# A change to a kernel

A Trainium2 kernel in raw Bass. Each change is traced through the code before it is run; then its result is given, and at the end why.

## The inputs

From the reference program:

~~~python
D_MODEL = 1024
BATCH = 1
SEQ = 512
DEPTH = 1
MEM_LEN = 256
HEAD_DIM = 64
CONV_CH = D_MODEL // 4
ATTN_HEADS = (3 * D_MODEL // 4) // HEAD_DIM
ATTN_WIDTH = ATTN_HEADS * HEAD_DIM
MIX_WIDTH = CONV_CH + ATTN_WIDTH
IN_WIDTH = 2 * CONV_CH + 3 * ATTN_WIDTH
CONV_KERNEL = 31
DILATED_BRANCHES = ((128, 1), (512, 4), (2048, 16))
ROPE_THETA = 10000.0
MEM_HEADS = 4
MEM_HEAD_DIM = D_MODEL // MEM_HEADS
N_GROUPS = 4
EXPERTS_PER_GROUP = 8
N_EXPERTS = N_GROUPS * EXPERTS_PER_GROUP
TOP_K = 2
EXPERT_FF = D_MODEL // 2
DISPATCH_BLOCK = 256
NORM_EPS = 1e-6
LN_EPS = 1e-5
N_HEADS_ATTN = 8
D_ATTN = N_HEADS_ATTN * HEAD_DIM
Q_BLOCK = 128
D_SSM = D_MODEL // 2
SSM_GROUP = 16
N_SSM_GROUPS = D_SSM // SSM_GROUP
SSM_STATE = 64
DT_MIN = 1e-3
DT_MAX = 1e-1
N_EXPERT_GROUPS = 4
N_EXPERTS_2 = N_EXPERT_GROUPS * EXPERTS_PER_GROUP
D_EXPERT = D_MODEL // 4
D_IN_PROJ = 3 * D_ATTN + N_HEADS_ATTN + D_SSM + 2 * D_MODEL
EPS = 1e-6
NEG_INF = -1e30
_drawn_inputs = setup_inputs
def setup_inputs(seed=0):
    out = dict(first_inputs(seed))
    for name, value in second_inputs(seed + 1).items():
        if name != "x":
            out[name + "_2"] = value
    return out
def setup_inputs(seed=0):
    import zlib
    import numpy as np
    out = dict(_drawn_inputs(seed))
    spreads = {}
    factors = {'xattn_norm_g': 4.065,
     'mem_norm_g': 3.891,
     'b_router': 5.224,
     'norm_mix_g_2': 3.472,
     'q_norm_g_2': 8.0,
     'k_norm_g_2': 6.496,
     'ssm_A_re_2': 64.0,
     'ssm_B_re_2': 3.155,
     'ssm_B_im_2': 3.254,
     'b_router_group_2': 28.421,
     'b_router_expert_2': 17.942,
     'b_group': 3.398,
     'norm_ffn_g_2': 5.241}
    for name, (base, spread) in spreads.items():
        noise = np.random.default_rng([zlib.crc32(name.encode()), seed]).standard_normal(out[name].shape)
        drawn = base * np.exp(spread * noise) if base else spread * noise
        out[name] = __import__('jax').numpy.asarray(drawn.astype(out[name].dtype))
    for name, factor in factors.items():
        out[name] = (out[name] * factor).astype(out[name].dtype)
    return out
~~~

## The kernel

This version passes the check below. Parts that the changes do not touch are left out, as marked.

~~~python
import math
from contextlib import ExitStack
import numpy as np
import concourse.bass as bass
from concourse import mybir
P = 128
F32 = mybir.dt.float32
I32 = mybir.dt.int32
ACT = mybir.ActivationFunctionType
ALU = mybir.AluOpType
AX = mybir.AxisListType.X
D = 1024
SEQ = 512
T = SEQ // P
# ... lines 15 to 23 left out
NE = 32
# ... lines 25 to 33 left out
SS = 16
# ... lines 35 to 38 left out
RING = 4
EXPERT_RING = 6
WORK = 12288
# ... lines 42 to 76 left out
def shared_semaphores():
# ... lines 78 to 127 left out
    for what, family, first, n in (("lt", "sp_exp", 3, T), ("lsum", "k_done", 4, T), ("rowtok", "sp_ang", 1, 1),
# ... lines 129 to 146 left out
def recycled_semaphores():
# ... lines 148 to 152 left out
    earlier = ("raw_ready", "rot_c_ready", "swap_used", "rotated", "conv_tap", "conv_turned", "conv_done",
               "ctok_in", "ln_done", "ln_sig", "angles", "ln_var", "ln_rstd", "sines", "swapped_0", "zeros", "zeroed",
               "halves_set", "a1_norm_act", "id_in", "mem_in", "sp_ra", "sp_sin", "x5_max", "x5_norm",
               "g_ready", "gt_turned", "gt_out", "ks_ready", "sp_done", "tab_sin", "g_late")
# ... lines 157 to 160 left out
def build(nc, a, out):
    es = ExitStack()
    with es:
# ... lines 164 to 166 left out
        def S(name):
            name = RECYCLED.get(name, name)
            name = SHARED.get(name, (name, 0))[0]
            if name not in sems:
                sems[name] = es.enter_context(nc.semaphore(name))
            return sems[name]
        def since(name):
            return SHARED.get(name, (name, 0))[1]
        ps = es.enter_context(nc.psum_tensor("ps", [P, 8, 512], F32))
        ring = sb("ring", [P, EXPERT_RING, KD * 512])
        spare = ring[:, RING:EXPERT_RING, :].rearrange("p a n -> p (a n)")
# ... lines 178 to 181 left out
        work = sb("work", [P, WORK])
# ... lines 183 to 186 left out
        junk2 = spare[:, 0:D]
# ... lines 188 to 193 left out
        class Area:
            def __init__(self, start=0):
                self.at = start
            def take(self, *shape):
                n = int(np.prod(shape))
                v = work[:, self.at:self.at + n]
# ... lines 200 to 208 left out
        def end_stage(name, eng):
            stage_n[name] += 1
            eng.drain().then_inc(S("stage_done"), 1)
            eng.wait_ge(S("stage_done"), 3 * stage_n[name])
        def pass_stage(name, eng):
            stage_n[name] += 1
            eng.drain().then_inc(S("stage_done"), 1)
# ... lines 216 to 276 left out
        def load_part(sp, part):
            for i, (nm, w, c0, c1) in enumerate(chunks):
# ... lines 279 to 294 left out
                elif nm[0] == "h":
                    sp.dma_start(place_of(nm).rearrange("p (a n) -> p a n", n=256),
                                 Hm[:, 8 * hf:8 * hf + 8, :].rearrange("p i (c n) -> p (i c) n", c=2)[:, :, 32:288]
# ... lines 298 to 357 left out
        ctok = spare[:, 1024:2048].rearrange("p (t n) -> p t n", t=T)
        big1 = spare[:, 2048:4156]
        cpad = big1[:, 0:1084].rearrange("p (c n) -> p c n", c=2)
        cacc = big1[:, 1084:2108].rearrange("p (c n) -> p c n", c=2)
        mask1 = spare[:, 6208:6208 + 3 * P + SEQ]
        cos_t, sin_t = xn[:, 0, 0:SEQ], xn[:, 0, SEQ:D]
        raw_swapped = lambda f: work[:, 9216 + 512 * (f % 2):9728 + 512 * (f % 2)]
# ... lines 365 to 368 left out
        big2 = spare[:, 4160:6208].rearrange("p (a n) -> p a n", a=2)
        posi = spare[:, 7168:7680].bitcast(I32)
# ... lines 371 to 496 left out
        def stage1_dve(dve):
# ... lines 498 to 528 left out
            dve.drain().then_inc(S("angles"), 1)
# ... lines 530 to 625 left out
        pr1 = lambda i: (junk2 if i % 4 < 2 else work[:, WORK - D:WORK])[:, (i % 2) * 512:(i % 2) * 512 + 512]
        pT1 = lambda hp: (spare[:, 2048:6144] if hp % 2 else kept[:, 2 * T * D:3 * T * D]).rearrange(
            "p (m c q) -> p m c q", m=2, c=4)
        sq1 = lambda hp: spare[:, 7168 + 512 * (hp % 2):7680 + 512 * (hp % 2)]
        var1, rstd1, sd1 = st[:, 56:60], st[:, 60:64], st[:, 24:28]
        memx = work[:, 9216:11264].rearrange("p (m n) -> p m n", m=MT)
        memT = work[:, 9216:11264].rearrange("p (m k n) -> p m k n", m=MT, k=KD)
        def kv(u):
            at = (6144, 3072)[u // 2 % 2] + 512 * (u // 4) + 256 * (u % 2)
            return work[:, at:at + 256]
# ... lines 636 to 800 left out
                                                    scale=col("mem_g", k))
                    last.then_inc(S("m4_out"), 1)
                if i >= 5 and i % 4 == 1 and (i - 5) // 4 < KV_IN_LOOP - 1:
                    keep_kv(act, (i - 5) // 4, loop_bank)
                if i == N1 + 6:
                    keep_kv(act, KV_IN_LOOP - 1, loop_bank)
                if i >= 15 and (i - 15) % 8 == 0:
                    hp = (i - 15) // 8
                    act.wait_ge(S("a1_pv"), since("a1_pv") + hp + 1)
                    nc.scalar.activation(sq1(hp), ps[:, 6, :], ACT.Square).then_inc(S("a1_sq"), 1)
                    nc.scalar.activation(hT[:, 2 + hp, :], ps[:, 6, :], ACT.Identity, scale=col("attn_out_g", hp)).then_inc(
                        S("a1_out"), 1)
            keep_kv(act, KV_IN_LOOP, ps[:, 3, 0:256])
            nc.scalar.activation(sc[:, 0, :], col("log_dt", 0, SS), ACT.Exp).then_inc(S("sp_exp"), 1)
            end_stage("act", act)
        def attn1_pool(pool):
            for j in range(N1):
                if not by_act(j):
                    pool.wait_ge(S("a1_rden"), since("a1_rden") + j + 1)
                    nc.gpsimd.tensor_scalar(pr1(j), pr1(j), rden[:, j:j + 1], None, ALU.mult).then_inc(S("a1_norm"), 1)
            pool.wait_ge(S("nm_var"), since("nm_var") + 1)
            nc.gpsimd.tensor_tensor(rstd1, var1, halves[:, 0:T], ALU.pow).then_inc(S("nm_rstd"), 1)
        def conv_mix_pe(pe):
            for t in range(T):
                pe.wait_ge(S("nm_xn"), since("nm_xn") + t + 1)
            for k in range(2):
                for t in range(T):
                    last = nc.tensor.transpose(ps[:, 4 + k, t * P:t * P + P], ctok[:, t, k * P:k * P + P], ident[:, :])
                last.then_inc(S("nm_turned"), 1)
        def conv_mix_act(act):
            for k in range(2):
                act.wait_ge(S("nm_turned"), since("nm_turned") + k + 1)
                nc.scalar.activation(hT[:, k, :], ps[:, 4 + k, :], ACT.Identity, scale=col("conv_out_g", k)).then_inc(
                    S("m4_out"), 1)
        A5 = Area(kx_end := 5 * 2048)
        pxT = lambda h: (work[:, 0:1024] if h % 2 else big1[:, 0:1024]).rearrange("p (m q) -> p m q", m=MT)
        qx = lambda f: work[:, 512 * f:512 * f + 512] if f < 2 else work[:, 8192 + 512 * f:8704 + 512 * f]
        def mem_act(act):
            s5_scalars_act(act)
            conv_mix_act(act)
        def s5_tables_act(act):
            act.wait_ge(S("sp_tab"), 1)
            nc.scalar.activation(tab_cs, tab_cs, ACT.Sin).then_inc(S("tab_sin"), 1)
        zeros = work[:, WORK - D:WORK]
        Gm = nc.dram_tensor("ssm_g", [P, SS * PAIR], F32).ap()
        Hm = nc.dram_tensor("ssm_h", [P, SS, 2 * 288], F32).ap()
        Tm = nc.dram_tensor("ssm_t", [4, P, 4, 2, 256], F32).ap()
        Km = nc.dram_tensor("ssm_tabs", [P, 3 * SS * CH], F32).ap()
        small = work[:, 8192:9216]
        raw_bc = work[:, 5120:6144]
        B_bar = raw_bc[:, 0:512].rearrange("p (c i n) -> p c i n", c=2, n=16)
        C_raw = raw_bc[:, 512:1024].rearrange("p (c i n) -> p c i n", c=2, n=16)
        sc = small[:, 0:320].rearrange("p (a b) -> p a b", b=SS)
        pw = small[:, 320:608].rearrange("p (c e b) -> p c e b", c=2, b=SS)
        nim = small[:, 608:752].rearrange("p (e b) -> p e b", b=SS)
        prv = small[:, 752:1008].rearrange("p (c e b) -> p c e b", c=2, b=SS)
        tab_cs = work[:, 0:2 * SS * CH].rearrange("p (a s n) -> p a s n", a=2, n=CH)
        tab_r = junk2[:, :].rearrange("p (s n) -> p s n", n=CH)
        by_quad = lambda v: v.rearrange("p (f q) n -> p q f n", q=4)
        B_mask = spare[:, 7168:8192].rearrange("p (c i h n) -> p c i h n", c=2, i=SS, h=2)
        H_buf = spare[:, 3072:5376].rearrange("p (a f c e h n) -> p a f c e h n", a=2, f=2, c=2, e=9, h=2)
        H_tmp = spare[:, 5376:6528].rearrange("p (a f e n) -> p a f e n", a=4, f=2, e=9)
# ... lines 863 to 869 stand in the diff
        def pair_of(n):
            return n // 4 + 4 * (n % 4)
        def s5_scalars_act(act):
            act.wait_ge(S("sp_ra"), 1)
            nc.scalar.activation(sc[:, 3, :], sc[:, 1, :], ACT.Exp).then_inc(S("sp_exp"), 1)
            nc.scalar.activation(sc[:, 15, :], sc[:, 1, :], ACT.Exp, scale=float(STEPS)).then_inc(S("sp_exp"), 1)
            act.wait_ge(S("sp_ang"), 1)
            nc.scalar.activation(sc[:, 5:7, :], sc[:, 5:7, :], ACT.Sin).then_inc(S("sp_sin"), 1)
        def s5_scalars_dve(dve):
            def L(i):
                link("dve", dve, i)
            v = lambda i: sc[:, i, :]
            ar, ai = col("a_re", 0, SS), col("a_im", 0, SS)
            dve.wait_ge(S("sp_exp"), 1)
            L(dve.tensor_tensor(v(1), ar, v(0), ALU.mult))
            dve.sem_inc(S("sp_ra"), 1)
            L(dve.tensor_tensor(v(2), ai, v(0), ALU.mult))
            sin_cos_dve(dve, v(2), v(4), v(5), v(6), True)
            dve.sem_inc(S("sp_ang"), 1)
            dve.wait_ge(S("sp_exp"), 2)
            dve.wait_ge(S("sp_sin"), 1)
            L(dve.tensor_tensor(pw[:, 0, 1, :], v(3), v(5), ALU.mult))
            L(dve.tensor_tensor(pw[:, 1, 1, :], v(3), v(6), ALU.mult))
            L(dve.memset(pw[:, 0, 0, :], 1.0))
            L(dve.memset(pw[:, 1, 0, :], 0.0))
            L(dve.tensor_scalar(v(9), pw[:, 0, 1, :], -1.0, None, ALU.add))
            L(dve.tensor_tensor(v(11), ar, ar, ALU.mult))
            L(dve.tensor_tensor(v(12), ai, ai, ALU.mult))
            L(dve.tensor_tensor(v(11), v(11), v(12), ALU.add))
            L(dve.reciprocal(v(11), v(11)))
            L(dve.tensor_tensor(v(12), v(9), ar, ALU.mult))
            L(dve.tensor_tensor(v(13), pw[:, 1, 1, :], ai, ALU.mult))
            L(dve.tensor_tensor(v(12), v(12), v(13), ALU.add))
            L(dve.tensor_tensor(v(12), v(12), v(11), ALU.mult))
            L(dve.tensor_tensor(v(13), pw[:, 1, 1, :], ar, ALU.mult))
            L(dve.tensor_tensor(v(14), v(9), ai, ALU.mult))
            L(dve.tensor_tensor(v(13), v(13), v(14), ALU.subtract))
            L(dve.tensor_tensor(v(13), v(13), v(11), ALU.mult))
            for n in (1, 2, 4):
                tmp = junk[:, 0:4 * n * SS].rearrange("p (a e b) -> p a e b", a=4, b=SS)
                lo = [pw[:, c, 1:n + 1, :] for c in range(2)]
                by = [pw[:, c, n:n + 1, :].to_broadcast([P, n, SS]) for c in range(2)]
                L(dve.tensor_tensor(tmp[:, 0], lo[0], by[0], ALU.mult))
                L(dve.tensor_tensor(tmp[:, 1], lo[1], by[1], ALU.mult))
                L(dve.tensor_tensor(tmp[:, 2], lo[0], by[1], ALU.mult))
                L(dve.tensor_tensor(tmp[:, 3], lo[1], by[0], ALU.mult))
                L(dve.tensor_tensor(pw[:, 0, n + 1:2 * n + 1, :], tmp[:, 0], tmp[:, 1], ALU.subtract))
                L(dve.tensor_tensor(pw[:, 1, n + 1:2 * n + 1, :], tmp[:, 2], tmp[:, 3], ALU.add))
            L(dve.tensor_scalar(nim[:, :, :], pw[:, 1], -1.0, None, ALU.mult))
            for s in range(STEPS):
                L(dve.tensor_copy(prv[:, :, (s % 2) * 4 + s // 2, :], pw[:, :, STEPS - 1 - s, :]))
            dve.sem_inc(S("sp_done"), 1)
            L(dve.tensor_scalar(v(7), v(2), float(STEPS), None, ALU.mult))
            L(dve.tensor_scalar(v(4), v(7), 1.0 / TWO_PI, ROUND, ALU.mult, ALU.add))
            L(dve.tensor_scalar(v(4), v(4), -ROUND, None, ALU.add))
            for c in split_two_pi():
                L(dve.scalar_tensor_tensor(v(7), v(4), -c, v(7), ALU.mult, ALU.add))
            L(dve.tensor_scalar(v(8), v(7), 3072.0, None, ALU.add))
            L(dve.tensor_scalar(v(8), v(8), -3072.0, None, ALU.add))
            L(dve.tensor_tensor(v(16), v(7), v(8), ALU.subtract))
            full = [P, SS, CH]
            chunk = row("iota_chunk").unsqueeze(1).to_broadcast(full)
            fl = lambda w: w.rearrange("p a b -> p (a b)")
            ts = tab_cs[:, 1]
            turn = work[:, 2048:3072].rearrange("p (s n) -> p s n", n=CH)
# ... lines 935 to 939 left out
        def s5_tables_dve(dve, piece):
# ... lines 941 to 947 left out
            turn = work[:, 2048:3072].rearrange("p (s n) -> p s n", n=CH)
# ... lines 949 to 957 left out
                L(dve.tensor_scalar(fl(ts), fl(ts), -math.pi, math.pi, ALU.max, ALU.min))
                dve.sem_inc(S("sp_tab"), 1)
            else:
                dve.wait_ge(S("sp_exp"), 3)
                L(dve.tensor_copy(tab_r, v(15).unsqueeze(2).to_broadcast(full)))
                L(dve.memset(tab_r[:, :, 0:1], 0.0))
                dve.sem_inc(S("tab_sin"), 1)
        def s5_matrices_pool(pool):
            done = [0]
            def op(ins):
                ins.then_inc(S("pool_chain"), 1)
                done[0] += 1
            def settle():
                pool.wait_ge(S("pool_chain"), done[0])
            tt = nc.gpsimd.tensor_tensor
            halves = (slice(0, 64), slice(64, P))
            after_stage(pool, 2)
            pool.dma_start(raw_bc, a["ssm_bc"]).then_inc(S("bc_in"), 16)
            op(nc.gpsimd.memset(spare[:, 3072:5376], 0.0))
            op(nc.gpsimd.memset(spare[:, 7168:8192], 0.0))
            pool.wait_ge(S("sp_done"), 1)
            pool.wait_ge(S("bc_in"), 16)
            kr, ki = (sc[:, i, :].unsqueeze(2).to_broadcast([P, SS, 16]) for i in (12, 13))
            op(tt(B_tmp[:, 0], B_bar[:, 0], kr, ALU.mult))
            op(tt(B_tmp[:, 1], B_bar[:, 1], ki, ALU.mult))
            op(tt(B_tmp[:, 2], B_bar[:, 1], kr, ALU.mult))
            op(tt(B_tmp[:, 3], B_bar[:, 0], ki, ALU.mult))
            settle()
            op(tt(B_bar[:, 0], B_tmp[:, 0], B_tmp[:, 1], ALU.subtract))
            op(tt(B_bar[:, 1], B_tmp[:, 2], B_tmp[:, 3], ALU.add))
            settle()
            for c in range(2):
                for h, r in enumerate(halves):
                    op(nc.gpsimd.tensor_copy(B_mask[r, c, :, h, :], B_bar[r, c]))
            settle()
            for u in range(8):
                Q, f0 = u // 2, 2 * (u % 2)
                sh = [P, 2, 9, 16]
                cr, ci = (by_quad(C_raw[:, c])[:, Q, f0:f0 + 2, :].unsqueeze(2).to_broadcast(sh) for c in range(2))
                are, nai = (w.rearrange("p e (f q) -> p q f e", q=4)[:, Q, f0:f0 + 2, :].unsqueeze(3).to_broadcast(sh)
                            for w in (pw[:, 0], nim))
                settle()
                op(tt(H_tmp[:, 0], cr, are, ALU.mult))
                op(tt(H_tmp[:, 1], ci, nai, ALU.mult))
                op(tt(H_tmp[:, 2], cr, nai, ALU.mult))
                op(tt(H_tmp[:, 3], ci, are, ALU.mult))
                settle()
                if u >= 2:
                    pool.wait_ge(S(f"h_out{u % 2}"), 16 * (u // 2))
                for h, r in enumerate(halves):
                    op(tt(H_buf[r, u % 2, :, 0, :, h, :], H_tmp[r, 0], H_tmp[r, 1], ALU.add))
                    op(tt(H_buf[r, u % 2, :, 1, :, h, :], H_tmp[r, 2], H_tmp[r, 3], ALU.subtract))
                    if u == 0 and h == 0:
                        resnorm_pool("n5", 0, 1)
                        pool.wait_ge(S("n5_rstd"), since("n5_rstd") + 1)
                settle()
                pool.dma_start(by_quad(Hm)[:, Q, f0:f0 + 2, :],
                               spare[:, 3072 + 1152 * (u % 2):4224 + 1152 * (u % 2)].rearrange("p (f n) -> p f n", f=2)
                               ).then_inc(S(f"h_out{u % 2}"), 16)
                if 1 <= u < T:
                    resnorm_pool("n5", u, u + 1)
                if u == T:
# ... lines 1020 to 1025 stand in the diff
                Q, f0 = u // 2, 2 * (u % 2)
                op(nc.gpsimd.memset(spare[:, 3072 + 1024 * u:4096 + 1024 * u], 0.0))
                sh = [P, 2, 8, 16]
                br, bi = (by_quad(B_bar[:, c])[:, Q, f0:f0 + 2, :].unsqueeze(2).to_broadcast(sh) for c in range(2))
                are, aim = (prv[:, c].rearrange("p e (f q) -> p q f e", q=4)[:, Q, f0:f0 + 2, :].unsqueeze(3).to_broadcast(sh)
                            for c in range(2))
                settle()
                op(tt(G_tmp[:, 0], br, are, ALU.mult))
                op(tt(G_tmp[:, 1], bi, aim, ALU.mult))
                op(tt(G_tmp[:, 2], br, aim, ALU.mult))
                op(tt(G_tmp[:, 3], bi, are, ALU.mult))
                settle()
                area = spare[:, 3072 + 1024 * u:4096 + 1024 * u].rearrange("p (f c e h n) -> p f c e h n", f=2, c=2, e=8, h=2)
                for h, r in enumerate(halves):
                    op(tt(area[r, :, 0, :, h, :], G_tmp[r, 0], G_tmp[r, 1], ALU.subtract))
# ... lines 1041 to 1053 stand in the diff
                pool.dma_start(Tm[s // 2, :, :, s % 2, 32 * s:256], KS[:, :, 0:256 - 32 * s]).then_inc(S("t_out"), 16)
        def s5_late_dve(dve):
            def L(i):
                link("dve", dve, i)
            tt = dve.tensor_tensor
            dve.wait_ge(S("tab_out"), 32)
            dve.wait_ge(S("pool_chain"), since("pool_chain") + 8)
            dve.wait_ge(S("n5_turned"), since("n5_turned") + T)
            L(dve.memset(xn_flat, 0.0))
            for u in range(4, 8):
                Q, f0 = u // 2, 2 * (u % 2)
                sh = [P, 2, 8, 16]
                br, bi = (by_quad(B_bar[:, c])[:, Q, f0:f0 + 2, :].unsqueeze(2).to_broadcast(sh) for c in range(2))
                are, aim = (prv[:, c].rearrange("p e (f q) -> p q f e", q=4)[:, Q, f0:f0 + 2, :].unsqueeze(3).to_broadcast(sh)
                            for c in range(2))
                L(tt(G_tmp_late[:, 0], br, are, ALU.mult))
                L(tt(G_tmp_late[:, 1], bi, aim, ALU.mult))
                L(tt(G_tmp_late[:, 2], br, aim, ALU.mult))
                L(tt(G_tmp_late[:, 3], bi, are, ALU.mult))
                area = xn_flat[:, 1024 * (u - 4):1024 * (u - 3)].rearrange("p (f c e h n) -> p f c e h n", f=2, c=2, e=8, h=2)
                for h, r in enumerate((slice(0, 64), slice(64, P))):
                    L(tt(area[r, :, 0, :, h, :], G_tmp_late[r, 0], G_tmp_late[r, 1], ALU.subtract))
                    L(tt(area[r, :, 1, :, h, :], G_tmp_late[r, 2], G_tmp_late[r, 3], ALU.add))
                dve.sem_inc(S("g_late"), 1)
        def s5_turn_pe(pe, n):
            if n < 8:
                pe.wait_ge(S("g_ready"), n // 2 + 1)
            else:
                pe.wait_ge(S("g_late"), n // 2 - 3)
            if n:
                pe.wait_ge(S("gt_out"), n)
            for b in range(4):
                last = nc.tensor.transpose(ps[:, 6, b * P:b * P + P], G_of(n)[:, b * P:b * P + P], ident[:, :])
            last.then_inc(S("gt_turned"), 1)
            if n % 4 == 3:
                q = n // 4
                pe.wait_ge(S("hq_in"), 32 * (q + 1))
                if q:
                    pe.wait_ge(S("ks_ready"), 2 * q)
                for f in range(4):
# ... lines 1094 to 1100 stand in the diff
            act.wait_ge(S("gt_turned"), n + 1)
            nc.scalar.copy(G_of(n), ps[:, 6, :]).then_inc(S("gt_out"), 1)
            act.wait_ge(S("gt_out"), n + 1)
            act.dma_start(Gm[:, PAIR * i:PAIR * i + PAIR], G_of(n)).then_inc(S(f"g_out{n % 2}"), 16)
        def s5_kernel_dve(dve, q):
            dve.wait_ge(S("k_done"), q + 1)
            dve.tensor_copy(KS[:, q, 32:256], ps[:, 7, 32:256]).then_inc(S("ks_ready"), 1)
            dve.scalar_tensor_tensor(KS[:, q, 0:32], col("eye32", 0, 32), col("ssm_d", q), ps[:, 7, 0:32], ALU.mult,
                                     ALU.add).then_inc(S("ks_ready"), 1)
        NX = MEM_HEADS * T
        XSCALE = (D // MEM_HEADS) ** -0.5
        def xattn_pe(pe):
            pe.wait_ge(S("n5_hd"), since("n5_hd") + T)
            pe.wait_ge(S("n5_ha"), since("n5_ha") + T)
            for c in range(2):
                arrived(pe, f"w_xq{c}")
                if c == 1:
                    pe.wait_ge(S("m4_out"), since("m4_out") + 22)
                for i in range(4):
                    last = accumulate(ps[:, 4 * c + i, :], [(weight(f"w_xq{c}")[:, k, i * P:i * P + P], hT[:, k, :])
                                                            for k in range(KD)])
                    last.then_inc(S("q5_sum"), 1)
                pe.wait_ge(S("q5_sum"), since("q5_sum") + 4 * (c + 1))
                pe.sem_inc(S("w_used0"), 1)
            end_stage("pe", pe)
            for i in range(NX + 2):
                if i < NX:
                    h, t = i // T, i % T
                    if i >= 2:
                        pe.wait_ge(S("x5_probs"), since("x5_probs") + i - 1)
                    accumulate(ps[:, i % 2, 0:MEM], [(qx(2 * h + e)[:, t * P:t * P + P], kx(2 * h + e))
                                                     for e in range(2)]).then_inc(S("x5_scores"), 1)
                j = i - 2
                if j >= 0 and j % T == T - 1:
                    h = j // T
                    pe.wait_ge(S("x5_pT"), since("x5_pT") + j + 1)
                    for e in range(2):
                        if h >= 1:
                            pe.wait_ge(S("x5_out"), since("x5_out") + 2 * h - 1 + e)
                        accumulate(ps[:, 4 + e, :], [(vx(m, 2 * h + e), pxT(h)[:, m, :])
                                                     for m in range(MT)]).then_inc(S("x5_pv"), 1)
                if i < NX:
                    s5_turn_pe(pe, i)
                j = i - 1
                if 0 <= j < NX:
                    pe.wait_ge(S("x5_norm"), since("x5_norm") + j + 1)
                    if j >= 2:
                        pe.wait_ge(S("x5_pT"), since("x5_pT") + j - 1)
                    for m in range(MT):
                        last = nc.tensor.transpose(ps[:, 2 + j % 2, m * P:m * P + P], pr(j)[:, m * P:m * P + P], ident[:, :])
                    last.then_inc(S("x5_turned"), 1)
            end_stage("pe", pe)
        def xattn_act(act):
            for u in (KV_IN_LOOP + 1, KV_IN_LOOP + 2):
                keep_kv(act, u, ps[:, 4 + u % 2, 0:256])
            act.wait_ge(S("tab_out"), 32)
            for f in range(KD):
                act.wait_ge(S("q5_sum"), since("q5_sum") + f + 1)
                nc.scalar.mul(qx(f), ps[:, f, :], -XSCALE)
            end_stage("act", act)
            for i in range(NX + 2):
                if 1 <= i <= NX:
                    s5_turned_act(act, i - 1)
                if i < NX:
                    act.wait_ge(S("x5_max"), since("x5_max") + i + 1)
                    if i >= 2:
                        act.wait_ge(S("x5_turned"), since("x5_turned") + i - 1)
                    nc.scalar.activation(pr(i)[:, 0:MEM], ps[:, i % 2, 0:MEM], ACT.Exp, bias=nmax[:, i:i + 1], scale=-1.0,
                                         accum_out=den[:, i:i + 1]).then_inc(S("x5_probs"), 1)
                if i >= 2 and (i - 2) % T == T - 1:
                    h = (i - 2) // T
# ... lines 1172 to 1216 left out
        RT = work[:, 9728:WORK]
# ... lines 1218 to 1618 left out
        xg = work[:, 0:4 * D].rearrange("p (a n) -> p a n", a=4)
        xTb = work[:, 4 * D:6 * D].rearrange("p (a k s) -> p a k s", a=2, k=KD)
        yb = work[:, 6 * D:8 * D].rearrange("p (a n) -> p a n", a=4)
        gb = work[:, 8 * D:8 * D + 512].rearrange("p (a n) -> p a n", a=2)
        hb = work[:, 8 * D + 512:9 * D].rearrange("p (a n) -> p a n", a=2)
        hTb = work[:, 9 * D:9 * D + 512].rearrange("p (a c s) -> p a c s", a=2, c=2)
# ... lines 1625 to 1648 left out
        def unit_view(ff, at):
            size = KD * ff
            if at < n_extra(ff):
                start = 5632 + size * (n_extra(ff) - 1 - at)
                return work[:, start:start + size]
# ... lines 1654 to 1755 left out
                    nc.scalar.activation(gb[:, i % 2, 0:hw], ps[:, 0, 0:hw], ACT.Silu).then_inc(S(f"silu{m}"), 1)
                if i == 0:
                    n("gtab", 1)
                    nc.scalar.copy(gslot[:, 0:NE], ps[:, 7, 0:NE]).then_inc(S(f"gslot{m}"), 1)
                    n("gslot", 1)
                j = i - 1
                if j >= 0:
                    n("ysum", j + 1)
                    if j >= 4:
                        act.wait_ge(S(f"yadd{m}_{j % 4}"), since(f"yadd{m}_{j % 4}") + 16 * (j // 4))
                    nc.scalar.activation(yb[:, j % 4, :], ps[:, 6 + j % 2, :], ACT.Identity,
                                         scale=gslot[:, expert(j):expert(j) + 1]).then_inc(S(f"yready{m}"), 1)
        def moe_dve(dve, m, ff, gain):
            hw = ff // 2
            n = lambda what, v: dve.wait_ge(S(f"{what}{m}"), since(f"{what}{m}") + v)
            g0 = COLS[gain][0]
            def take_x(j):
                n("xturned", j + 1)
                if j >= 2:
                    n("up", 2 * j - 2)
                dve.tensor_tensor(xTb[:, j % 2, :, :], turned_x,
                                  cols[:, g0:g0 + KD].unsqueeze(2).to_broadcast([P, KD, P]), ALU.mult
                                  ).then_inc(S(f"xready{m}"), 1)
            late_dve(m, 0)
            take_x(0)
            for i in range(NE + 1):
                j = i - 1
                if j >= 0:
                    n("hturned", j + 1)
                    if j >= 2:
                        n("ysum", j - 1)
                    dve.tensor_copy(hTb[:, j % 2, 0:hw // P, :],
                                    ps[:, 4 + j % 2, 0:hw].rearrange("p (c s) -> p c s", s=P)).then_inc(
                        S(f"hTready{m}"), 1)
                if i == 9:
                    late_dve(m, 4)
                if i < NE:
                    n("silu", i + 1)
                    n("up", i + 1)
                    if i >= 2:
                        n("hturned", i - 1)
                    dve.tensor_tensor(hb[:, i % 2, 0:hw], gb[:, i % 2, 0:hw], ps[:, 1, 0:hw], ALU.mult).then_inc(
                        S(f"hready{m}"), 1)
                    if i % 2 == 0 and i // 2 + 1 < NE // 2:
                        take_x(i // 2 + 1)
                if i in (2, 3, 4):
                    late_dve(m, i - 1)
        def moe_pool(pool, m):
            pool.wait_ge(S(f"rowtok{m}"), since(f"rowtok{m}") + 1)
            pool.wait_ge(S(f"hmid{m}"), since(f"hmid{m}") + 16 * T)
            def gather(j):
                if j >= 4:
                    pool.wait_ge(S(f"xturned{m}"), since(f"xturned{m}") + j - 3)
                pool.indirect_dma_start(out=xg[:, j % 4, :], out_offset=None, in_=hmid,
                                        in_offset=bass.IndirectOffsetOnAxis(ap=rowtok[:, j:j + 1], axis=0),
                                        bounds_check=SEQ - 1, oob_is_err=False).then_inc(S(f"xg{m}_{j % 4}"), 16)
            for j in range(4):
                gather(j)
            pool.wait_ge(S(f"xinit{m}"), since(f"xinit{m}") + 16 * T)
            for e in range(NE):
                pool.wait_ge(S(f"yready{m}"), since(f"yready{m}") + e + 1)
                if e >= NG:
                    pool.wait_ge(S(f"yadd{m}_{e % NG}"), since(f"yadd{m}_{e % NG}") + 16 * (e // NG))
# ... lines 1819 to 1824 stand in the diff
                    over_gather(pool, m, rowtok[:, NE // 2:NE // 2 + 1])
                if e == NE - 4:
                    add_rows(pool, m, rowdst[:, NE + NOV:NE + NOV + 1], yb[:, 0, :]).then_inc(S(f"over{m}_store"), 16)
        def added(pool, m):
            for g in range(NG):
                pool.wait_ge(S(f"yadd{m}_{g}"), since(f"yadd{m}_{g}") + 16 * EG)
        def add_rows(pool, m, rows_, src):
            return pool.indirect_dma_start(out=by_half(acc(m)), out_offset=bass.IndirectOffsetOnAxis(ap=rows_, axis=0),
                                           in_=src, in_offset=None, bounds_check=2 * SEQ - 1, oob_is_err=False,
                                           compute_op=ALU.add)
        def over_gather(pool, m, tokens):
            pool.indirect_dma_start(out=xg[:, 0, :], out_offset=None, in_=hmid,
                                    in_offset=bass.IndirectOffsetOnAxis(ap=tokens, axis=0),
                                    bounds_check=SEQ - 1, oob_is_err=False).then_inc(S(f"over{m}_x"), 16)
        def unit_source(ff, kind, wa, wb, wc, e):
            if kind == "d":
                return wc[0, e].rearrange("(h i c) n -> i h (c n)", h=2, c=ff // 2 // P)
            return (wa if kind == "a" else wb)[0, e].rearrange("(p k) n -> p (k n)", p=P)
        def unit_target(ff, kind, at):
            view = unit_view(ff, at)
            return view.rearrange("p (h n) -> p h n", h=2) if kind == "d" else view
        def moe_sp(sp, m, wa, wb, wc, ff):
            def load(at, half=None):
                kind, e = UNITS[at]
                dst, src = unit_target(ff, kind, at), unit_source(ff, kind, wa, wb, wc, expert(e))
                if half is not None:
                    cut = slice(KD * ff // 2 * half, KD * ff // 2 * half + KD * ff // 2)
                    dst, src = dst[:, cut], src[:, cut]
                sp.dma_start(dst, src).then_inc(S(unit_signal(m, ff, at)), 16)
            def rows_sent(tiles):
                sp.wait_ge(S(f"n{m}_turned"), since(f"n{m}_turned") + tiles)
                sp.wait_ge(S(f"hmid{m}"), since(f"hmid{m}") + 16 * tiles)
            def x_sent(tiles):
                sp.wait_ge(S(f"xinit{m}"), since(f"xinit{m}") + 16 * tiles)
            def turned_used():
                sp.wait_ge(S(f"logits{m}"), since(f"logits{m}") + T)
            def first_gathered():
                sp.wait_ge(S(f"xg{m}_0"), since(f"xg{m}_0") + 16)
            if ff == FF1:
                sp.wait_ge(S("w_used0"), since("w_used0") + 14)
                load(1)
                load(2)
                sp.wait_ge(S("x5_pv"), since("x5_pv") + KD)
                sp.wait_ge(S("t_out"), 16 * STEPS)
                load(0)
                for b in range(2):
                    sp.wait_ge(S(f"g_out{b}"), 16 * SS // 2)
                load(3)
                load(4)
                for at in (5, 6):
                    sp.wait_ge(S("w_used0"), since("w_used0") + 10 + at)
                    load(at)
                rows_sent(2)
                load(7, 0)
                x_sent(2)
                load(8, 0)
                rows_sent(4)
                load(7, 1)
                turned_used()
                first_gathered()
                load(9)
                x_sent(4)
                load(8, 1)
# ... lines 1888 to 2040 left out
        sp_ = lambda at, *shape: (lambda v: v if len(shape) == 1 else v.rearrange("p (a b) -> p a b", a=shape[0]))(
            spare[:, at:at + int(np.prod(shape))])
        wk_ = lambda at, *shape: (lambda v: v if len(shape) == 1 else v.rearrange("p (a b) -> p a b", a=shape[0]))(
            work[:, at:at + int(np.prod(shape))])
# ... lines 2045 to 2047 left out
        final_g = work[:, 11264:12288]
        ysT = sp_(3072, NU, SEQ)
        fbuf = spare[:, 5248:5248 + 3 * SEQ].rearrange("p (a n) -> p a n", a=3)
        wf = sb("wf", [P, KD * H2])
        wfv = wf[:, :].rearrange("p (k n) -> p k n", k=KD)
        tabs = work[:, 0:3 * SS * CH]
        tab = lambda i, hf: work[:, SS * CH * i + 512 * hf:SS * CH * i + 512 * hf + 512]
        U2 = work[:, 3072:5120].rearrange("p (i s n) -> p i s n", i=SS, s=4)
        Ut = work[:, 5120:7168].rearrange("p (i q n) -> p i q n", i=SS, q=2)
        Xs = work[:, 7168:9216].rearrange("p (c i n) -> p c i n", c=2, n=CH)
        rot = lambda i: work[:, 9216 + 512 * i:9216 + 512 * i + 512]
        Yst = work[:, 3072:5120].rearrange("p (f t i n) -> p f t i n", f=2, i=4, t=STEPS)
# ... lines 2060 to 2323 left out
        prf = lambda j: (junk2 if j % 4 < 2 else spare[:, 5248:6272])[:, (j % 2) * 512:(j % 2) * 512 + 512]
        bias2 = lambda hp, m: wk_(8192 + 1024 * (hp % 2) + 512 * m, SEQ)
        def pTf(hp, m):
            if hp % 2:
                return ring[:, 0 if m else 3, 2048:4096]
            return work[:, 2048 + 1920 * m:3968 + 1920 * m]
# ... lines 2330 to 2694 left out
            ranks_pe(6)
            moe_pe(pe, 6, FF1)
            over_pe(pe, 6, FF1)
            pe.wait_ge(S("pool_over"), 1)
            for what in OVER_NAMES:
                pe.sem_clear(S(f"over6_{what}"))
            entry_pe(pe)
            s5_pe(pe)
            glu_pe(pe)
            fox_in_pe(pe)
            fox_pe(pe)
            mix2_pe(pe)
            resnorm_pe("r8", "n9", lambda k: mixT[:, k, :], ["w_out_20", "w_out_21"], 1, 9)
            ranks_pe(9)
            moe_pe(pe, 9, FF2)
            over_pe(pe, 9, FF2)
        @block.scalar
        def _(act):
            stage1_act(act)
            attn1_act(act)
            mem_act(act)
            resnorm_act("r3", "n5", "xattn_g")
            s5_tables_act(act)
            xattn_act(act)
            resnorm_act("r5", "n6", "moe_g", 6)
            moe_act(act, 6, FF1)
            over_act(act, 6, FF1)
            entry_act(act)
            s5_act(act)
            glu_act(act)
            fox_in_act(act)
            fox_act(act)
            mix2_act(act)
            resnorm_act("r8", "n9", "ffn2_g", 9)
            moe_act(act, 9, FF2)
            over_act(act, 9, FF2)
        @block.vector
        def _(dve):
            stage1_dve(dve)
            attn1_dve(dve)
            s5_scalars_dve(dve)
            resnorm_dve("r3", "n5", "xattn_g")
            xattn_dve(dve)
            resnorm_dve("r5", "n6", "moe_g", 6)
            slots_dve(6)
            moe_dve(dve, 6, FF1, "moe_g")
            over_dve(dve, 6, FF1, "moe_g")
            entry_dve(dve)
            s5_dve(dve)
            glu_dve(dve)
            fox_in_dve(dve)
            fox_dve(dve)
            mix2_dve(dve)
            resnorm_dve("r8", "n9", "ffn2_g", 9)
            slots_dve(9)
            moe_dve(dve, 9, FF2, "ffn2_g")
            over_dve(dve, 9, FF2, "ffn2_g")
        @block.gpsimd
        def _(pool):
            stage1_pool(pool)
            attn1_pool(pool)
            s5_matrices_pool(pool)
            moe_route_pool(pool, 6, a["wr1"])
# ... lines 2758 to 2763 stand in the diff
            moe_route_pool(pool, 9, a["wr2"])
            moe_pool(pool, 9)
            over_pool(pool, 9)
def columns(v, n):
    return np.asarray(v, np.float32).reshape(n, P).T
def host_arrays(i):
    f = lambda n: np.asarray(i[n])
    cols = np.zeros((P, NCOL), np.float32)
    def put(name, v):
        cols[:, COLS[name][0]:COLS[name][1]] = v
    put("mix_g", columns(f("mix_norm_g")[0], KD))
    put("xattn_g", columns(f("xattn_norm_g")[0], KD))
    put("mem_g", columns(f("mem_norm_g")[0], KD))
    put("moe_g", f("moe_norm_g")[0].reshape(P, KD))
    put("conv_out_g", columns(f("conv_out_g")[0], 2))
    put("attn_out_g", columns(f("attn_out_g")[0], 6))
    put("dw_b", columns(f("conv_dw_b")[0], 2))
    put("dw_w", f("conv_dw_w")[0].reshape(TAPS, 2, P).transpose(2, 1, 0).reshape(P, 2 * TAPS))
    put("mix2_g", columns(f("norm_mix_g_2")[0], KD))
    put("ffn2_g", f("norm_ffn_g_2")[0].reshape(P, KD))
    put("qn_g", np.tile(f("q_norm_g_2")[0], 2).reshape(P, 1))
    put("kn_g", np.tile(f("k_norm_g_2")[0], 2).reshape(P, 1))
    put("ssm_d", f("ssm_D_2")[0].reshape(4, 4, 32).transpose(0, 2, 1).reshape(P, 4))
    put("a_re", columns(f("ssm_A_re_2")[0].reshape(-1), SS))
    put("a_im", columns(f("ssm_A_im_2")[0].reshape(-1), SS))
    put("log_dt", columns(np.repeat(f("ssm_log_dt_2")[0], 64), SS))
    cols[0:H2, COLS["forget_b"][0]] = f("b_forget_2")[0]
    half = np.arange(P) % 32
    put("inv_freq", (1.0 / (10000.0 ** (half.astype(np.float32) * np.float32(2.0 / 64)))).astype(np.float32).reshape(P, 1))
    put("eye32", np.tile(np.eye(32, dtype=np.float32), (4, 1)))
    put("rot_sign", np.where(np.arange(P) % 64 < 32, -1.0, 1.0).reshape(P, 1))
    put("row_half", (2 * SEQ + (np.arange(P) >= SLOT)).astype(np.float32).reshape(P, 1))
    put("sum36", np.tile(np.eye(64, NG + NE, dtype=np.float32), (2, 1)))
    routers = {}
    for i_, (g, r) in enumerate((("group", "router"), ("router_group_2", "router_expert_2"))):
        cols[0:NG + NE, COLS[f"route_c{i_ + 1}"][0]] = np.concatenate([f(f"b_{g}")[0], f(f"b_{r}")[0]])
        padded = np.zeros((D, 64), np.float32)
        padded[:, 0:NG] = f(f"w_{g}")[0]
        padded[:, NG:NG + NE] = f(f"w_{r}")[0]
        routers[f"wr{i_ + 1}"] = padded.reshape(P, KD * 64)
    rows = np.zeros((1, NROW), np.float32)
    def putr(name, v):
        rows[0, ROWS[name][0]:ROWS[name][1]] = v
    putr("ln_g", f("conv_ln_g")[0])
    putr("ln_b", f("conv_ln_b")[0])
    putr("down_g", NG - np.arange(NG))
    putr("down_e", NE - np.arange(NE))
    slot = np.arange(P)
    putr("iota_slot", slot)
    rank_of = rows[0, ROWS["iota_slot"][0]:ROWS["iota_slot"][1]]
    for rank in range(SLOT):
        turn, group = divmod(rank, 8)
        if turn % 2:
            group = 7 - group
        rank_of[32 * (turn // 4) + 4 * group + turn % 4] = rank
    putr("iota_block", SLOT * np.arange(NOV + 1))
    putr("first_row", SLOT * np.arange(NE))
    putr("over_row", SLOT * (NE - 1 - np.arange(NE)))
    putr("over_step", SLOT * np.arange(1, SEQ // SLOT))
    putr("iota_over", np.arange(NOV))
    putr("iota_chunk", np.arange(CH))
    diff = np.arange(P)[:, None] - np.arange(3 * P + SEQ)[None, :] + 3 * P
    c = (np.abs(diff) <= 64).astype(int) + ((np.abs(diff) <= 256) & (diff % 4 == 0)) + (diff % 16 == 0)
# ... lines 2827 to 2851 left out
~~~

## The check

Each version is built for the chip and then run in the instruction-level simulator with its race detector on. The run must end, and the outputs must be finite and agree with the reference within bounds. A version can fail by a data race, a semaphore race, a deadlock, NaN or inf, wrong values, a read of memory that it has not written, or a refusal by the build. The simulator fills memory that was never written with NaN and refuses most reads of bytes that still belong to an earlier tile. The race detector takes semaphore waits and drains, with what follows from them, as order. Queue order serves between TensorE's matmuls and transposes, except in the row-tile case below; on another engine it does not order a compute instruction's write after an earlier compute instruction's read, whatever the distance. It also counts as data races, when nothing orders them, two engines on one PSUM bank and 32-partition quadrant, reads included; two matmuls from different row tiles of one tiling mode into one bank and quadrant; and two Pool instructions in which different Q7 cores both read or both write the same 16 partitions, the cores being counted from each operand's start partition. A wait on an engine's compute instruction covers its earlier compute instructions. Most reads of SBUF or PSUM bytes last written under another tensor's name are refused, padding included.

## Change 1, to the kernel above

~~~diff
--- before.py
+++ after.py
@@ -863,7 +863,7 @@
         G_tmp = work[:, 2048:3072].rearrange("p (a f e n) -> p a f e n", a=4, f=2, e=8)
         G_tmp_late = work[:, 1024:2048].rearrange("p (a f e n) -> p a f e n", a=4, f=2, e=8)
         B_tmp = spare[:, 5376:6400].rearrange("p (a i n) -> p a i n", a=4, n=16)
-        Hq = work[:, 1024:3072].rearrange("p (f c n) -> p f c n", f=4, c=2)
+        Hq = [v.rearrange("p (f n) -> p f n", f=4) for v in (spare[:, 1024:2048], work[:, 1024:2048])]
         KS = work[:, 5120:6144].rearrange("p (q n) -> p q n", q=4)
         def G_of(n):
             return spare[:, 3072 + PAIR * n:3072 + PAIR * (n + 1)] if n < 8 else xn_flat[:, PAIR * (n - 8):PAIR * (n - 7)]
@@ -1020,6 +1020,13 @@
                     pool.wait_ge(S("tab_sin"), 2)
                     pool.dma_start(Km[:, 0:2 * SS * CH], work[:, 0:2 * SS * CH]).then_inc(S("tab_out"), 16)
                     pool.dma_start(Km[:, 2 * SS * CH:3 * SS * CH], junk2[:, :]).then_inc(S("tab_out"), 16)
+            def h_rows(q):
+                if not q:
+                    pool.wait_ge(S("n5_turned"), since("n5_turned") + T)
+                    pool.wait_ge(S("g_late"), 4)
+                    pool.wait_ge(S("tab_out"), 32)
+                for c in range(2):
+                    pool.dma_start(Hq[c], by_quad(Hm)[:, q, :, 288 * c:288 * c + 256]).then_inc(S("hq_in"), 16)
             for b in range(2):
                 pool.wait_ge(S(f"h_out{b}"), 16 * 4)
             for u in range(4):
@@ -1041,13 +1048,11 @@
                     op(tt(area[r, :, 1, :, h, :], G_tmp[r, 2], G_tmp[r, 3], ALU.add))
                 settle()
                 pool.sem_inc(S("g_ready"), 1)
-            pool.wait_ge(S("g_late"), 4)
-            pool.wait_ge(S("tab_out"), 32)
-            for q in range(4):
-                if q:
-                    pool.wait_ge(S("k_done"), q)
-                for c in range(2):
-                    pool.dma_start(Hq[:, :, c, :], by_quad(Hm)[:, q, :, 288 * c:288 * c + 256]).then_inc(S("hq_in"), 16)
+                if u == 1:
+                    h_rows(0)
+            for q in range(1, 4):
+                pool.wait_ge(S("k_done"), q)
+                h_rows(q)
             pool.wait_ge(S("ks_ready"), 8)
             pool.wait_ge(S("zeroed"), 16 * (STEPS - 1))
             for s in range(STEPS):
@@ -1094,7 +1099,7 @@
                     for c in range(2):
                         last = nc.tensor.matmul(ps[32 * f:32 * f + 32, 7, 0:256],
                                                 B_mask[:, c, q + 4 * f, :, :].rearrange("p h n -> p (h n)"),
-                                                Hq[:, f, c, :], start=c == 0, stop=c == 1)
+                                                Hq[c][:, f, :], start=c == 0, stop=c == 1)
                 last.then_inc(S("k_done"), 1)
         def s5_turned_act(act, n):
             i = pair_of(n)
@@ -1819,6 +1824,8 @@
                 add_rows(pool, m, rowdst[:, expert(e):expert(e) + 1], yb[:, e % 4, :]).then_inc(S(f"yadd{m}_{e % NG}"), 16)
                 if e % 2 == 1 and e // 2 + 4 < NE // 2:
                     gather(e // 2 + 4)
+                if e == NE - 10 and m == 9:
+                    pool.drain()
                 if e == NE - 8:
                     pool.wait_ge(S(f"planned{m}"), since(f"planned{m}") + 1)
                     pool.wait_ge(S(f"xturned{m}"), since(f"xturned{m}") + NE // 2 - 3)
@@ -2758,6 +2765,7 @@
             moe_pool(pool, 6)
             over_pool(pool, 6)
             entry_pool(pool)
+            pool.drain()
             fox_in_pool(pool)
             fox_pool(pool)
             mix2_pool(pool)
~~~

### Trace

1. The hunks in order.
 - Hunk 1: `Hq` becomes a list of two [128, 4, 256] views. c=0 lies in `spare[:, 1024:2048]` and c=1 in `work[:, 1024:2048]`. It was one view of `work[:, 1024:3072]`.
 - Hunk 2: new helper `h_rows(q)` on Pool. For q=0 it waits on `n5_turned`, `g_late` 4 and `tab_out` 32, then issues two DMAs that raise `hq_in`.
 - Hunk 3: `h_rows(0)` runs inside the G loop after u=1. q=1..3 follow the loop, each behind `k_done`.
 - Hunk 4: the matmul operand becomes `Hq[c][:, f, :]`, PSUM bank 7.
 - Hunk 5: a Pool drain at e=22 of `moe_pool`, for m=9 only.
 - Hunk 6: a Pool drain after `entry_pool`.

2. Shapes. `by_quad(Hm)[:, q, :, 288*c : 288*c+256]` is [128, 4, 256]. `Hq[c]` is 1024 columns split f=4, n=256, which matches. The matmul moving operand `Hq[c][:, f, :]` is [128, 256] contiguous, as legal as the earlier slice. The output at partitions 32f of bank 7 is unchanged. This closes.

3. Bytes of the c=1 half. `work[:, 1024:2048]` was the second half of `tab_cs` and is also `G_tmp_late`. The table is sent by the Pool DMA into `Km`, and `tab_out` 32 covers it. `G_tmp_late` is last read by DVE in unit u=7, and the `g_late` increment to 4 comes after that unit's linked operations. `h_rows(0)` waits for both. `G_tmp` is `work[:, 2048:3072]` and no longer overlaps `Hq`, so units u=2,3 may write their scratch while the Hq rows are in use.

4. Bytes of the c=0 half. `spare[:, 1024:2048]` held `ctok`, read by PE in `conv_mix_pe`. PE reaches the n5 transposes later, so `n5_turned` + T covers that read. `junk2` ends at 1024, `big1` starts at 2048 and the H buffers start at 3072. The definition of `pr` and the norm scratch are left out, so a further user cannot be ruled in or out.

5. Are the H rows in DRAM before they are read? Each `h_out{b}` is raised by four stores, and the loop `pool.wait_ge(S(f"h_out{b}"), 16 * 4)` stands before the G loop. `h_rows(0)` is called after it. Closed.

6. Can the new waits deadlock? Before u=2, Pool waits for `g_late` 4. DVE's late part waits for `tab_out` 32 and `pool_chain` + 8. The count of 8 is two memsets, four products and the two `B_bar` writes, all long done. It also waits for `n5_turned`. None of these needs `g_ready` 3. PE at n=0..3 needs `g_ready` 1 and 2, already raised. At n=3 it needs `hq_in` 32, which before the change also depended on `g_late` 4. The first use of `g_ready` 3 is n=4, after that wait. No cycle is visible.

7. What did the old order protect besides `G_tmp`? Formerly `hq_in` could reach 32 only after all four Pool units, so `k_done` 1 implied that u=2 and u=3 were finished. Now `k_done` 1 implies only u=0 and u=1. The consumer of `k_done` on DVE is `s5_kernel_dve(q)`: `dve.wait_ge(S("k_done"), q + 1)`, then writes to `KS[:, q, 32:256]` and `KS[:, q, 0:32]`.

8. Where is KS? `KS = work[:, 5120:6144]`, so `KS[:, 0, :]` is `work[:, 5120:5376]`. `raw_bc = work[:, 5120:6144]`, and `B_bar = raw_bc[:, 0:512]` with c outermost. Therefore `B_bar[:, 0]` is exactly `work[:, 5120:5376]`. The two are the same bytes.

9. Who still reads `B_bar`? Pool unit u=2 has Q=1, f0=0 and reads `br` at i = 1, 5. Unit u=3 has Q=1, f0=2 and reads i = 9, 13. These are columns 5136:5152, 5200:5216, 5264:5280 and 5328:5344. The reads are in `tt(G_tmp[:, 0], br, are, ...)` and `tt(G_tmp[:, 2], br, aim, ...)`. All those columns lie within the two DVE writes of q=0.

10. Is there an order by another route? Pool issues the two Hq DMAs and proceeds to u=2 with nothing waiting on K. PE at n=3 waits for `g_ready` 2, `gt_out` 3 and `hq_in` 32, runs the eight matmuls and raises `k_done` to 1. DVE may then write. Nothing in `s5_kernel_dve` waits for `g_ready` 3 or 4 or for a later `pool_chain` value. `ks_ready` is waited for by PE and by the end of Pool, on the wrong side of this hazard.

11. Could the place of the call in `xattn_dve` order it? That body is left out. PE at n=7 waits for `ks_ready` 2, so the q=0 call must come before DVE needs anything PE issues after n=7. `g_ready` 4 is waited for at n=6. Only a call behind the scores of i=7, or behind PE's transposes of that span, would inherit u=3. A call around i=4, 5 or 6 inherits at most `g_ready` 3 through n=4, and u=3 stays unordered. The narrow safe window cannot be excluded, but no printed line puts the call there.

12. Do the later quads suffer? For q=1, Pool issues `h_rows(1)` after the whole G loop, so `KS[:, 1]` (5376:5632, `B_bar[:, 1]`) is written after u=3. `KS[:, 2:4]` covers `C_raw`, last read in the H loop. DVE's own late units finished before `g_late` 4. Only q=0 is exposed.

13. Refill of Hq for q≥1: `k_done` q is raised on the last matmul of the previous quad, and the Trainium skill's TensorE page says matmuls complete in program order. Both halves are free then. `hq_in` reaches 32(q+1) with two DMAs per quad, none overlapping the next quad's. No early pass is possible.

14. The two Pool drains only add waiting for earlier Pool instructions. At e=22 and before `fox_in_pool`, no earlier Pool compute depends on later Pool work in the printed lines. They change no count.

15. Weighing. Shapes, the new Hq bytes and the deadlock question close as far as the print shows. The fault is the alias of `KS[:, 0]` with `B_bar[:, 0]`: DVE writes after `k_done` 1 while Pool units 2 and 3 still have to read. The forecast is a data race in SBUF. The doubt left is the unseen position of the q=0 call and the unseen users of `spare[:, 1024:2048]`.

Verdict before the run: it fails with a data race (chance of passing: 27 in 100).

### Result

The version failed with a data race.

~~~text
RaceCondition: Single-core race (core 0)
WRITE(work) without proper synchronization with prior op READ(work) which is Pool instruction #173, but this WRITE is only synchronized with Pool instructions through #167.
Prior Instruction I-11808 :  PL TensorTensor out=[dt.float32@work_set+2560:[[12288, 128], [1, 256]]] in=[dt.float32@work_set+5136:[[12288, 128], [64, 2], [0, 8], [1, 16]], dt.float32@work_set+9073:[[12288, 128], [4, 2], [16, 8], [0, 16]]] op=AluOpType.mult  update:S[pool_chain]++1
Current Instruction I-9711 : DVE TensorCopy wait:S[k_done]>=1 out=[dt.float32@work_set+5152:[[12288, 128], [1, 224]]] in=[dt.float32@ps_set+3616:[[4096, 128], [1, 224]]]  update:S[ks_ready]++1
~~~

## Why change 1 failed

Another version passed the same check. Against the failing version:

~~~diff
--- before.py
+++ after.py
@@ -1109,6 +1109,8 @@
             act.dma_start(Gm[:, PAIR * i:PAIR * i + PAIR], G_of(n)).then_inc(S(f"g_out{n % 2}"), 16)
         def s5_kernel_dve(dve, q):
             dve.wait_ge(S("k_done"), q + 1)
+            if not q:
+                dve.wait_ge(S("g_ready"), 4)
             dve.tensor_copy(KS[:, q, 32:256], ps[:, 7, 32:256]).then_inc(S("ks_ready"), 1)
             dve.scalar_tensor_tensor(KS[:, q, 0:32], col("eye32", 0, 32), col("ssm_d", q), ps[:, 7, 0:32], ALU.mult,
                                      ALU.add).then_inc(S("ks_ready"), 1)
~~~

The message reports a Pool read and a DVE write of `work` with nothing between them.

The Pool read is in unit u=2 of the G loop, `op(tt(G_tmp[:, 2], br, aim, ALU.mult))`. Its output is 2048 + 2·256 = 2560. Its `br` has Q=1, f0=0, so i = 1 and 5, which gives columns 5136:5152 and 5200:5216. The DVE write is `dve.tensor_copy(KS[:, q, 32:256], ...)` at q=0, columns 5152:5376, and it covers 5200:5216. `KS` and `raw_bc`, which holds `B_bar`, are both `work[:, 5120:6144]`.

Before the change both Hq DMAs of q=0 followed all four G units, so `k_done` 1 implied that the reads were finished. With `if u == 1:` / `h_rows(0)`, PE at n=3 needs from Pool only `g_ready` 2 and `hq_in` 32. `k_done` can reach 1 while u=2 and u=3 still read.

The repair's `dve.wait_ge(S("g_ready"), 4)` cures this. Pool raises the fourth increment after the `settle()` of u=3, and nothing Pool needs for it waits for KS.

The rule is in the message: the write is synchronized only through Pool #167, the read is #173. The Trainium skill's overview calls unsynced concurrent access to the same memory a real hazard, so on a chip the G rows could come out wrong if DVE overtakes Pool (not run).

The trace in hindsight. The forecast was right. Step 7 decided it, by asking what the old place of the Hq DMAs had protected. Steps 8 and 9 gave the aliased columns, and step 10 the missing order. The message names the u=2 read and the first DVE write.

Step 11 rested on the left-out body of `xattn_dve`; the message settles that the call inherits only Pool instructions through #167. Step 4's doubt about other users of `spare[:, 1024:2048]` is settled for the checker, since the passing version keeps that Hq half. Step 6's answer on deadlock and step 14's on the drains also stand in a version that passed.

To carry over. When DMAs are issued earlier on a queue, list every wait that their semaphore feeds, directly or through another engine. For each buffer written behind those waits, check by column number whether the work now left after the DMAs still reads the same bytes under another name.
